# A change to a kernel

A Trainium2 kernel in raw Bass. Each change is traced through the code before it is run; then its result is given, and at the end why.

## The inputs

From the reference program:

~~~python
D_MODEL = 1024
BATCH = 1
SEQ = 512
DEPTH = 1
N_FOURIER_GROUPS = 4
FOURIER_GROUP_DIM = 128
FOURIER_WIDTH = N_FOURIER_GROUPS * FOURIER_GROUP_DIM
DIL_PATTERNS = ((128, 1), (512, 4), (2048, 16))
N_DIL_GROUPS = 3
HEADS_PER_DIL_GROUP = 4
DIL_HEAD_DIM = 64
DIL_HEADS = N_DIL_GROUPS * HEADS_PER_DIL_GROUP
DIL_WIDTH = DIL_HEADS * DIL_HEAD_DIM
DIL_OUT_WIDTH = HEADS_PER_DIL_GROUP * DIL_HEAD_DIM
MEM_LEN = 256
MEM_HEADS = 4
MEM_HEAD_DIM = 128
MEM_WIDTH = MEM_HEADS * MEM_HEAD_DIM
N_BRANCHES = 3
COL_A_END = FOURIER_WIDTH
COL_B_END = COL_A_END + 3 * DIL_WIDTH
COL_C_END = COL_B_END + MEM_WIDTH
COL_TOTAL = COL_C_END + N_BRANCHES * D_MODEL
REL_BUCKETS = 32
REL_MAX_DIST = 1024
PEER_HEADS = 8
PEER_KEYS = 128
PEER_EXPERTS = PEER_KEYS * PEER_KEYS
PEER_QUERY_DIM = 128
PEER_HALF = PEER_QUERY_DIM // 2
PEER_TOPK = 16
PEER_CHUNK = 128
ALPHA = (2.0 * DEPTH) ** 0.25
BETA = (8.0 * DEPTH) ** -0.25
LN_EPS = 1e-5
NEG_INF = -1e30
_drawn_inputs = setup_inputs
def setup_inputs(seed: int = 0) -> dict:
    key = jax.random.key(seed)
    ks = jax.random.split(key, 24)
    f32 = jnp.float32
    def nrm(k, shape, scale):
        return jax.random.normal(k, shape, f32) * scale
    return {
        "x": nrm(ks[0], (BATCH, SEQ, D_MODEL), 1.0),
        "mem": nrm(ks[1], (BATCH, MEM_LEN, D_MODEL), 1.0),
        "rel_bias": nrm(ks[2], (REL_BUCKETS, DIL_HEADS), 0.5),
        "ln0_g": 1.0 + nrm(ks[3], (D_MODEL,), 0.02),
        "ln0_b": nrm(ks[4], (D_MODEL,), 0.02),
        "w_in": nrm(ks[5], (DEPTH, D_MODEL, COL_TOTAL), D_MODEL ** -0.5),
        "b_in": nrm(ks[6], (DEPTH, COL_TOTAL), 0.02),
        "w_a": nrm(ks[7], (DEPTH, FOURIER_WIDTH, D_MODEL), FOURIER_WIDTH ** -0.5),
        "w_b": nrm(ks[8], (DEPTH, DIL_OUT_WIDTH, D_MODEL), DIL_OUT_WIDTH ** -0.5),
        "w_c": nrm(ks[9], (DEPTH, MEM_WIDTH, D_MODEL), MEM_WIDTH ** -0.5),
        "w_mem_kv": nrm(ks[10], (DEPTH, D_MODEL, 2 * MEM_WIDTH), D_MODEL ** -0.5),
        "w_o": nrm(ks[11], (DEPTH, D_MODEL, D_MODEL), BETA * D_MODEL ** -0.5),
        "ln1_g": 1.0 + nrm(ks[12], (DEPTH, D_MODEL), 0.02),
        "ln1_b": nrm(ks[13], (DEPTH, D_MODEL), 0.02),
        "w_pq": nrm(ks[14], (DEPTH, D_MODEL, PEER_HEADS * PEER_QUERY_DIM), D_MODEL ** -0.5),
        "sub_keys1": nrm(ks[15], (DEPTH, PEER_KEYS, PEER_HALF), PEER_HALF ** -0.5),
        "sub_keys2": nrm(ks[16], (DEPTH, PEER_KEYS, PEER_HALF), PEER_HALF ** -0.5),
        "u_tab": nrm(ks[17], (DEPTH, PEER_EXPERTS, D_MODEL), D_MODEL ** -0.5),
        "v_tab": nrm(ks[18], (DEPTH, PEER_EXPERTS, D_MODEL), BETA),
        "ln2_g": 1.0 + nrm(ks[19], (DEPTH, D_MODEL), 0.02),
        "ln2_b": nrm(ks[20], (DEPTH, D_MODEL), 0.02),
    }
def setup_inputs(seed=0):
    import zlib
    import numpy as np
    out = dict(_drawn_inputs(seed))
    spreads = {}
    factors = {'b_in': 3.191, 'ln2_g': 2.836, 'ln2_b': 2.949}
    for name, (base, spread) in spreads.items():
        noise = np.random.default_rng([zlib.crc32(name.encode()), seed]).standard_normal(out[name].shape)
        drawn = base * np.exp(spread * noise) if base else spread * noise
        out[name] = __import__('jax').numpy.asarray(drawn.astype(out[name].dtype))
    for name, factor in factors.items():
        out[name] = (out[name] * factor).astype(out[name].dtype)
    return out
~~~

## The kernel

This version passes the check below. Parts that the changes do not touch are left out, as marked.

~~~python
from contextlib import ExitStack
import math
import numpy as np
import concourse.bass as bass
from concourse import mybir
F32 = mybir.dt.float32
F32R = mybir.dt.float32r
F16 = mybir.dt.float16
U32 = mybir.dt.uint32
U16 = mybir.dt.uint16
I32 = mybir.dt.int32
ALU = mybir.AluOpType
ACT = mybir.ActivationFunctionType
AX = mybir.AxisListType
P = 128
D = 1024
SEQ = 512
TILES = SEQ // P
EVEN, ODD = SEQ // 2 + 1, SEQ // 2 - 1
GT = 2
GW = GT * P
DK = D // P
MEM = 256
CHUNK = 256
RING = 4
LATE_RING = 3
BANKS = 8
BUCKETS = 32
DIL_HEADS = 4
HD = 64
DELTAS = 2 * P
TABLES = 2 * TILES - 1 + 2
BETA_CUTS = [0, 512, 1024, 1536, 1792, 2048, 2304]
BETA_GROUP = [0, 0, 0, 0, 1, 2]
SCALE_B = HD ** -0.5
SCALE_C = 128 ** -0.5
ALPHA = 2.0 ** 0.25
EPS = 1e-5
RSQRT_GUESS = float(0x5F3759DF)
HEADS = 8
TOPK = 16
KEYS = 128
LOWEST = -3.0e38
GROUPS = ((0,), (1, 2, 3))
WIDTHS = tuple(len(tiles) * P for tiles in GROUPS)
GATHER = (0, 1)
DENSE = (2, 3)
DN = len(DENSE) * HEADS
GN = len(GATHER) * HEADS
STEPS = DN + GN
ROWS = 5
TAB_RING = 3
KEY_ROWS = KEYS
CHUNKS = 2
CW = KEYS // CHUNKS
BT = 8
BI = 4
BATCHES = GW // BT
LAG = TOPK + 9
PAIRS_IN = GN * TOPK + LAG
TOP_AT = 6
GATE_UP = 2.0 ** 15
ACT_LAG = 2
YO_PAIRS, TAIL_PAIRS = 54, 64
TOP_PAIRS = 42
NORM_PAIRS = 6
REST_PAIRS = 13
SHARE_AFTER = 5
STEP_PAIR = 2
TOP_ROWS, TOP_COLS = 4, 4
CANDS = TOP_ROWS * TOPK + (TOPK - TOP_ROWS) * TOP_COLS
KEY_BITS, ROW_BITS = 7, 11
X_PAIRS = (9, 0)
V_PAIRS = (92, PAIRS_IN - TAIL_PAIRS - NORM_PAIRS - TOP_PAIRS - REST_PAIRS - sum(X_PAIRS) - 92)
SUM_FROM = TAIL_PAIRS + NORM_PAIRS + TOP_PAIRS + REST_PAIRS - LAG
SUMMED = range(SUM_FROM, SUM_FROM + X_PAIRS[0])
KEPT = 2 * BT
GRP = 8
GATED_LAG = 4
AHEAD = 4
LAST = 3
WIDE_FROM = 66
FAST = range(71, KEYS - LAST, 2)
HIGH_AHEAD, LOW_AHEAD = 3, 2
LATE_LAG = 6
OUT_CHUNKS = D // CHUNK
AHEAD_AT = {BATCHES // 8 + k * BATCHES // AHEAD: k for k in range(AHEAD)}
FIRST_STEPS = 4
TOP_PAIR = {40: 4, 80: 6, 108: 8, 134: 10, 166: 12, 198: 14}
YO_UNITS = 24
DOTS_UNTIL = 7
HELD, EXP_AT = 48, 51
TOP_FROM, TOP_END = 0, 56
BACK_AT = KEYS - 8
ZA, QK, VV, QC, GA = range(0, 2), range(2, 8), range(8, 11), range(11, 13), range(13, 25)
SPLIT = list(ZA) + list(QK) + list(QC)
HALF_K = DK // 2
SPLIT_X = 2 * TILES + 2
PAIRS = TILES * DIL_HEADS
BRANCH_ORDER = [(2 * jj + i, b) for jj in range(DK // 2) for b in range(3) for i in range(2)]
BRANCH_AT = {key: n for n, key in enumerate(BRANCH_ORDER)}
SIGS = 4
EARLY_GATES = 2
EARLY_NEXT = 1
EXTRA = 2
def tail_pairs(n):
    if n < YO_UNITS:
        if n < DOTS_UNTIL:
            return LAG * (n + 1) // DOTS_UNTIL
        return min(YO_PAIRS, LAG + (YO_PAIRS - LAG) * (n + 1 - DOTS_UNTIL) // (YO_UNITS - 2 - DOTS_UNTIL))
    return min(TAIL_PAIRS, YO_PAIRS + (n + 1 - YO_UNITS))
def chunk_pairs(c):
    return TAIL_PAIRS + NORM_PAIRS + TOP_PAIRS + REST_PAIRS + (X_PAIRS[0] + V_PAIRS[0] if c else 0)
def x_pairs(c, b):
    return chunk_pairs(c) + X_PAIRS[c] * b // BATCHES
def v_pairs(c, i):
    return x_pairs(c, BATCHES) + V_PAIRS[c] * i // CW
def by_vector(n):
    return n - max(0, min(n, SUMMED.stop) - SUMMED.start)
class Units:
    def __init__(self):
        self.index, self.bank, self.reader, self.ordinal, self.before = {}, {}, {}, {}, {}
        self.emptied = {"act": 0, "dve": 0}
        self.owner = [None] * BANKS
        self.turn = 0
    def add(self, key, reader, bank=None, width=1):
        if bank is None and width == 2:
            self.turn = (self.turn + self.turn % 2) % BANKS
            bank, self.turn = self.turn, (self.turn + 2) % BANKS
        if bank is None:
            bank, self.turn = self.turn, (self.turn + 1) % BANKS
        self.before[key] = {self.owner[b] for b in range(bank, bank + width)} - {None}
        for b in range(bank, bank + width):
            self.owner[b] = key
        self.index[key], self.bank[key], self.reader[key] = len(self.index), bank, reader
        self.emptied[reader] += 1
        self.ordinal[key] = self.emptied[reader]
def gate_units(g):
    gates = []
    for n in range(0, len(BRANCH_ORDER), 2):
        two = BRANCH_ORDER[n:n + 2]
        gates += [(("G", g, j, b), "act") for j, b in two] + [(("Yo", g, j, b), "dve") for j, b in two]
    return gates
def out_units(g):
    return [(("WO", g, c, r), "dve") for c in range(4) for r in range(len(GROUPS[g]))]
def score_units(g, n):
    return [(("SC", g, n), "act")]
def score_tiles(g):
    return DENSE + GROUPS[1][0:1] if g else GROUPS[0]
def query_units(g):
    out = [(("h1T", tile, q), "act") for tile in GROUPS[g] for q in range(2)]
    for n in range(HEADS):
        out.append((("Q", g, n), "act"))
        if n >= 1:
            out += score_units(g, n - 1)
    return out + score_units(g, HEADS - 1)
def tail_units():
    first, second = gate_units(0), gate_units(1)
    return (first + out_units(0) + second[:EARLY_NEXT] + query_units(0) + second[EARLY_NEXT:] + out_units(1)
            + query_units(1))
def dense_units():
# ... lines 162 to 170 left out
    for e in range(KEYS):
        out.append((("V", e), None))
        if CW + AHEAD + e < KEYS:
            out.append((("S", CW + AHEAD + e), "act"))
    return out
def plan():
# ... lines 177 to 223 left out
    for key, reader in dense_units():
        if key[0] == "S":
            u.add(key, reader, bank=key[1] % 2 + (6 if CW <= key[1] < CW + AHEAD else 0))
        elif key[0] == "X":
            u.add(key, reader, bank=2 + 2 * (key[1] % 2), width=2)
        elif key[0] == "ET":
            u.add(key, reader, bank=6 + key[1])
    return u
def chunk_of(key):
    what, g = key[0:2]
    if what == "h1T":
        return None
    if what == "G":
        return "in", GA[0] + 4 * key[3] + key[2] // 2, g
    if what == "Yo":
        return "abc"[key[3]], key[2] // 2, g
    if what == "WO":
        return "o", key[2], g
    return ("pq", key[2] // 2, g) if what == "Q" else None
def chunk_plan():
    c = []
    for n in range(4):
        c.append((("kv", n), ("kT", 2 * n + 1) if n < 2 else ("vm", n - 2, 1)))
    for n in list(ZA) + list(QK):
        c.append((("in", n), ("z", 2 * n + 1)))
    for n in QC:
# ... lines 250 to 253 left out
    for key, _ in tail_units():
        if chunk_of(key) is not None:
            final[chunk_of(key)] = key
    c += list(final.items())
    late = next(i for i, (key, _) in enumerate(c) if key == ("in", GA[0], 1))
    out, loads = [], {}
    held = {RING + j: ("S0", PAIRS - 1) for j in range(EXTRA)}
    for i, (key, last) in enumerate(c):
        if i < late:
            slot = i % RING
        elif i < late + EXTRA:
            slot = RING + i - late
        else:
            slot = (i - late - 1) % LATE_RING
        loads[slot] = loads.get(slot, 0) + 1
        out.append((key, last, slot, held.get(slot), 16 * loads[slot]))
        held[slot] = last
    return out, late
def build(nc, x, mem, rel_bias, ln0_g, ln0_b, w_in, b_in, w_a, w_b, w_c, w_mem_kv, w_o,
          ln1_g, ln1_b, w_pq, sub_keys1, sub_keys2, u_tab, v_tab, ln2_g, ln2_b,
          c_onehot, c_mask, c_chan, c_cos, c_sin, u_cols, out):
    beta_dram = nc.dram_tensor("beta_rows", [DIL_HEADS * TABLES, DELTAS], F32).ap()
    beta_copies = nc.dram_tensor("beta_copies", [DIL_HEADS * TABLES, P, DELTAS], F32).ap()
    gates_kept = nc.dram_tensor("gates_kept", [CW // GRP, P, GW // KEPT, GRP * KEPT], F32).ap()
    h_kept = nc.dram_tensor("h_kept", [P, GT * D], F32).ap()
    tile_rows = lambda t: t[0].rearrange("(m r) d -> r m d", r=TILES)
    x_rows, out_rows = tile_rows(x), tile_rows(out)
    units, (chunks, late) = plan(), chunk_plan()
    chunk_at = {c[0]: c for c in chunks}
    ctx = ExitStack()
    with ctx:
        def sb(name, shape, dt=F32):
            return ctx.enter_context(nc.sbuf_tensor(name, shape, dt))
        def sem(name):
            return ctx.enter_context(nc.semaphore(name))
        K = 256
        def parts_at(name, kb, size, k):
            with nc.sbuf_tensor(f"below_{name}", [P, kb * K], F32), nc.sbuf_tensor(name, [P, size * K], F32R) as t:
                return t[:].rearrange("p (k n) -> p k n", k=k)
        hT_high = [parts_at(f"hT_high{kb}", kb, 8, 4) for kb in (32, 178)]
        hT_low = parts_at("hT_low", 90, 16, DK)
        w_high = [[parts_at(f"w_high{kb}", kb, 4, 4) for kb in halves]
                  for halves in ((66, 70), (130, 134), (84, 152), (60, 156))]
        v_high = parts_at("v_high", 178, 8, 2)
        v_low = parts_at("v_low", 144, 24, 2 * TAB_RING)
        a_high = parts_at("a_high", 100, 4, 4)
        a_low = parts_at("a_low", 170, 4, 4)
        w_low = [parts_at(f"w_low{slot}", kb, 8, DK) for slot, kb in enumerate((40, 48, 162, 170))]
        arena = sb("arena", [P, 186 * K])
        def at(kb, size):
            return arena[:, kb * K:(kb + size) * K]
        h = at(0, 16).rearrange("p (r d) -> p r d", r=TILES)
        hT = at(16, 16).rearrange("p (k s) -> p k s", k=DK)
        gains = at(32, 8).rearrange("p (a d) -> p a d", a=2)
        slot01 = at(40, 16).rearrange("p (s k n) -> p s k n", s=2, k=DK)
        o_0 = at(56, 5).rearrange("p (k s) -> p k s", k=10)
        merged = at(66, 12).rearrange("p (k s) -> p k s", k=DK)
        sig = at(78, 6).rearrange("p (b s) -> p b s", b=SIGS)
        part = at(84, 3).rearrange("p (b s) -> p b s", b=2)
        qT = at(61, 3).rearrange("p (b s) -> p b s", b=2)
        scores = [at(170, 16).rearrange("p (s k) -> p s k", s=GN), at(88, 16).rearrange("p (s k) -> p s k", s=DN)]
        u_ring = at(104, 4 * ROWS).rearrange("p (j d) -> p j d", j=ROWS)
        v_ring = at(124, 4 * ROWS).rearrange("p (j d) -> p j d", j=ROWS)
        ut_ring = at(144, 4 * TAB_RING).rearrange("p (j k e) -> p j k e", j=TAB_RING, k=DK)
        vt_ring = at(156, 4 * TAB_RING).rearrange("p (j d) -> p j d", j=TAB_RING)
        acts = at(40, 64).rearrange("p (e t) -> p e t", e=CW)
        y_acc = hT[:, :, 0:P]
        ahead = hT[:, :, P:2 * P].rearrange("p (e r) t -> p e r t", e=AHEAD)
        onehots = arena[:, 8 * K:16 * K].bitcast(F16)
        hots = onehots.rearrange("p (b g x e t) -> p b g x e t", b=2, g=BT // BI, x=2, t=BI)
        hotg_1 = sb("hotg_1", [P, 2 * KEYS * BT], F16)
        hotg = [t.rearrange("p (g i e t) -> p g i e t", g=BT // BI, i=2, t=BI)
                for t in (vt_ring[:, TAB_RING - 1, :].bitcast(F16), hotg_1[:])]
        kept = at(170, 8).rearrange("p (j e t) -> p j e t", j=2, t=KEPT)
        gates_back = [t.rearrange("p (q e t) -> p q e t", e=GRP, t=KEPT) for t in (at(8, 8), at(170, 8))]
        slot23 = at(162, 16).rearrange("p (s k n) -> p s k n", s=2, k=DK)
        slot45 = at(124, 16).rearrange("p (s k n) -> p s k n", s=2, k=DK)
        o_1 = at(146, 15).rearrange("p (k s) -> p k s", k=10)
# ... lines 332 to 352 left out
        KK = sb("KK", [P, 2 * P])
# ... lines 354 to 386 left out
        ps = ctx.enter_context(nc.psum_tensor("ps", [P, BANKS, 512], F32))
# ... lines 388 to 403 left out
        u_used, v_used = sem("u_used"), sem("v_used")
        ut_landed = [sem(f"ut_landed{j}") for j in range(TAB_RING)]
        vt_landed = [sem(f"vt_landed{j}") for j in range(2 * TAB_RING)]
        vt_used = sem("vt_used")
        expert_ready, best_ready, gate_ready = sem("expert_ready"), sem("best_ready"), sem("gate_ready")
        logits_ready, exps_ready = sem("logits_ready"), sem("exps_ready")
# ... lines 410 to 413 left out
        gates_landed, regated = [sem(f"gates_landed{j}") for j in range(2)], sem("regated")
        h_out, h_in, h_scaled = sem("h_out"), sem("h_in"), sem("h_scaled")
        out_ready, out_stored = sem("out_ready"), sem("out_stored")
        v_high_ready, v_low_ready = sem("v_high_ready"), sem("v_low_ready")
        y_full = sem("y_full")
        def bank(key, lo=0, hi=512):
            return ps[:, units.bank[key], lo:hi]
        def two_banks(key, lo, hi):
            b = units.bank[key]
            return ps[:, b:b + 2, :].rearrange("p a b -> p (a b)")[:, lo:hi]
        def wait_full(eng, key):
            eng.wait_ge(full, units.index[key] + 1)
        def wait_done(eng, key):
            eng.wait_ge(emptied[units.reader[key]], units.ordinal[key])
        def tokens(g):
            return slice(GROUPS[g][0] * P, GROUPS[g][0] * P + WIDTHS[g])
        def attended_of(r):
            return o[0] if r == 0 else o[1][:, :, (r - 1) * P:r * P]
        def query(g, n):
            return qT[:, (g * HEADS + n) % 2, 0:WIDTHS[g]]
        def score_of(s):
            g, i = divmod(s, DN)
            return scores[g][:, i, :]
        def v_turn(e):
            if e < WIDE_FROM:
                return e % TAB_RING, e // TAB_RING, e - TAB_RING
            turn, j = divmod(e - WIDE_FROM, 2 * TAB_RING)
            if j >= TAB_RING:
                return j, turn, e - 2 * TAB_RING if turn else None
            return j, WIDE_FROM // TAB_RING + turn, e - 2 * TAB_RING if turn else e - TAB_RING
        def v_place(e):
            j = v_turn(e)[0]
            return vt_ring[:, j, :] if j < TAB_RING else ut_ring[:, j - TAB_RING].rearrange("p k e -> p (k e)")
        def v_parts(e):
            j = v_turn(e)[0]
            return v_high[:, FAST.index(e) % 2, :], v_low[:, j + TAB_RING if j < TAB_RING else j - TAB_RING, :]
        def a_parts(e):
            return a_high[:, FAST.index(e) % 4, :], a_low[:, FAST.index(e) % 4, :]
        def act_slot(e):
            return e if e < CW else e - CW - AHEAD
        def landed_at(n):
            return 16 * (n // ROWS + 1)
        def ring_place(slot):
            return (slot01, slot23, slot45)[slot // 2][:, slot % 2]
        def split_chunk(n):
            slot = chunk_at["in", n][2]
            high = w_high[1 + n if n in ZA else (n - QK[0]) % 2 if n in QK else n - QC[0] + 2]
            return high, slot01[:, slot] if slot < 2 else slot23[:, slot - 2], w_low[slot]
        def quads(ap):
            return ap.rearrange("p (a b) -> p a b", a=4)
        block = ctx.enter_context(nc.Block())
        @block.sync
        def _(sp):
            row = lambda a: a.rearrange("(a n) -> a n", a=1).broadcast_to([P, D])
            sp.dma_start(mem_sb, mem[0].rearrange("(m p) d -> p m d", p=P)).then_inc(mem_in, 16)
            def load(i):
                key, _, slot, before, _ = chunks[i]
                what, n = key[0:2]
                if before is not None:
                    wait_full(sp, before)
                dst = ring_place(slot)
                w = {"kv": w_mem_kv, "in": w_in, "a": w_a, "b": w_b, "c": w_c, "o": w_o, "pq": w_pq}[what]
                sp.dma_start(dst[:, 0:w.shape[2], :], w[n]).then_inc(ring_in[slot], 16)
            load(0)
            load(1)
            for r in range(TILES):
                sp.dma_start(h[:, r, :], x_rows[r]).then_inc(x_in, 16)
            for i in range(2, 8):
                load(i)
# ... lines 483 to 498 left out
            for i in range(EXTRA):
                load(late + i)
            for i in list(range(late - 4, late)) + list(range(late + EXTRA, len(chunks))):
                load(i)
            wait_full(sp, ("Yo", 1, DK - 1, 2))
            def u_table(e):
                if e >= TAB_RING:
                    wait_full(sp, ("S", e - TAB_RING))
                sp.dma_start(ut_ring[:, e % TAB_RING], u_cols[e]).then_inc(ut_landed[e % TAB_RING], 16)
            def v_table(e):
                j, _, before = v_turn(e)
                if before is None:
                    wait_full(sp, ("S", KEYS - 1))
                elif before >= 0:
                    sp.wait_ge(vt_used, before + 1)
                sp.dma_start(v_place(e), v_tab[0, e * KEYS:(e + 1) * KEYS, :]).then_inc(vt_landed[j], 16)
            for e in range(TAB_RING):
                u_table(e)
            sp.wait_ge(h1_ready, TILES)
# ... lines 518 to 520 left out
            wait_full(sp, ("Q", 1, HEADS - 1))
            for e in range(TAB_RING - 1):
                v_table(e)
            for e in range(TAB_RING, CW + TAB_RING):
                u_table(e)
            for q in range(GW // KEPT):
# ... lines 527 to 529 left out
                for b in range(q * KEPT // BT, (q + 1) * KEPT // BT):
                    if b in AHEAD_AT:
                        u_table(CW + AHEAD_AT[b] + TAB_RING)
            wait_full(sp, ("X", BATCHES - 1))
            v_table(TAB_RING - 1)
            def gates_in(j):
                if j >= 2:
                    sp.wait_ge(regated, j - 1)
                sp.dma_start(gates_back[j % 2].rearrange("p q e t -> p q (e t)"), gates_kept[j]).then_inc(gates_landed[j % 2], 16)
            for j in range(2):
                sp.wait_ge(gates_out[j], 16 * (GW // KEPT // 2))
            for e in range(TAB_RING, KEYS):
                if e == BACK_AT:
                    sp.wait_ge(u_used, GN * TOPK)
                    sp.wait_ge(h_out, 16)
                    sp.dma_start(h_back, h_kept.rearrange("p (r d) -> p r d", r=GT)).then_inc(h_in, 16)
                v_table(e)
                if CW + AHEAD + e < KEYS:
                    u_table(CW + AHEAD + e)
                if e < 2 + TAB_RING:
                    gates_in(e - TAB_RING)
                elif e % GRP == GRP - 1 and 2 * GRP < e < CW + 2:
                    gates_in(e // GRP)
            for n, t in enumerate(GATHER):
# ... lines 554 to 589 left out
            def u_row(s, k):
                n = s * TOPK + k
                if n >= ROWS:
                    pool.wait_ge(u_used, n - ROWS + 1)
                nc.gpsimd.indirect_dma_start(
                    out=u_ring[:, n % ROWS, :], out_offset=None, in_=u_tab[0],
                    in_offset=bass.IndirectOffsetOnAxis(ap=experts[:, s, k:k + 1], axis=0)
                    ).then_inc(u_landed[n % ROWS], 16)
            def v_row(s, k):
                n = s * TOPK + k
                if n >= ROWS:
                    if n - ROWS in SUMMED:
                        pool.wait_ge(v_summed, n - ROWS - SUMMED.start + 1)
                    else:
                        pool.wait_ge(v_used, by_vector(n - ROWS) + 1)
                nc.gpsimd.indirect_dma_start(
                    out=v_ring[:, n % ROWS, :], out_offset=None, in_=v_tab[0],
                    in_offset=bass.IndirectOffsetOnAxis(ap=experts[:, s, k:k + 1], axis=0)
                    ).then_inc(v_landed[n % ROWS], 16)
# ... lines 609 to 619 left out
        def _(pe):
            def begin(key):
                for k in sorted(units.before[key], key=lambda k: units.index[k]):
                    wait_done(pe, k)
            def chunk(key):
                _, _, slot, _, value = chunk_at[key]
                pe.wait_ge(ring_in[slot], value)
                return ring_place(slot)
            def mm(dst, lhsT, rhs, start, stop):
                return nc.tensor.matmul(dst, lhsT, rhs, start=start, stop=stop, skip_group_check=True)
            def product(key, dst, pairs):
                begin(key)
                for n, (lhsT, rhs) in enumerate(pairs):
                    last = mm(dst, lhsT, rhs, n == 0, n == len(pairs) - 1)
                last.then_inc(full, 1)
            def transposes(key, srcs):
                begin(key)
                for n, src in enumerate(srcs):
                    last = nc.tensor.transpose(bank(key, n * P, (n + 1) * P), src, ident[:])
                last.then_inc(full, 1)
# ... lines 640 to 669 left out
            def split_terms(n, k):
                high, _, low = split_chunk(n // 2)
                cols = slice((n % 2) * P, (n % 2 + 1) * P)
                w_h, w_l, x_h, x_l = high[k // HALF_K][:, k % HALF_K, cols], low[:, k, cols], \
                    hT_high[k // HALF_K][:, k % HALF_K, :], hT_low[:, k, :]
                return (w_h, x_l), (w_h, x_h), (w_l, x_h)
            def project_by_halves(n):
                key = ("z", n)
                begin(key)
                for half in (1, 0):
                    pe.wait_ge(split_ready, SPLIT_X + 2 if n // 2 else SPLIT_X // (1 + half))
                    for k in range(HALF_K * half, HALF_K * (half + 1)):
                        for i, (w, x) in enumerate(split_terms(n, k)):
                            last = mm(bank(key), w, x, half == 1 and k == HALF_K and i == 0,
                                      half == 0 and k == HALF_K - 1 and i == 2)
                last.then_inc(full, 1)
# ... lines 686 to 707 left out
            def project_split(n):
                pe.wait_ge(split_ready, SPLIT_X + 2 * SPLIT.index(n // 2))
                product(("z", n), bank(("z", n)), [term for k in range(DK) for term in split_terms(n, k)])
            for n in list(range(4, 16)) + list(range(22, 26)):
                project_split(n)
            wait_done(pe, ("z", 25))
            def raw_scores(i):
                r, hd = divmod(i, DIL_HEADS)
                key = ("S0", i)
                begin(key)
                rows = slice(HD * (hd % 2), HD * (hd % 2) + HD)
                toks = slice(r * P, (r + 1) * P)
                mm(two_banks(key, 768, 1024), zT[:, 12 + hd, toks], kT[:, hd, :], True, True)
                mm(two_banks(key, 0, 512), zT[rows, hd // 2, toks], zT[rows, 6 + hd // 2, :], True, True)
                for g in (1, 2):
                    last = mm(two_banks(key, 384 + 128 * g, 512 + 128 * g), zT[rows, 2 * g + hd // 2, toks],
                              zT[rows, 6 + 2 * g + hd // 2, toks], True, True)
                last.then_inc(full, 1)
# ... lines 726 to 812 left out
            def table_dots(e):
                key = ("S", e)
                pe.wait_ge(ut_landed[e % TAB_RING], 16 * (e // TAB_RING + 1))
                product(key, bank(key, 0, GW), [(ut_ring[:, e % TAB_RING, k, :], hT[:, k, GW:2 * GW]) for k in range(DK)])
            def scatter(b):
                key = ("X", b)
                pe.wait_ge(hot_ready, b + 1)
                begin(key)
                if b >= 2:
                    pe.wait_ge(spilled, b - 1)
                for t in range(BT):
                    into = ps[:, units.bank[key] + t // BI, t % BI:BI * KEYS:BI]
                    for i in range(2):
                        last = mm(into, hots[:, b % 2, t // BI, 1, :, t % BI], hotg[b % 2][:, t // BI, i, :, t % BI],
                                  i == 0, i == 1)
                last.then_inc(full, 1)
            def weigh(n):
                j = n - SUMMED.start
                if j == 0:
                    for e in range(CW - 2, CW):
                        wait_done(pe, ("S", e))
                pe.wait_ge(v_landed[n % ROWS], landed_at(n))
                pe.wait_ge(diag_ready, j + 1)
                for half in range(2):
                    last = mm(ps[:, half, :], diag[:, j % 2, :], v_ring[:, n % ROWS, half * 512:(half + 1) * 512],
                              j == 0, j == len(SUMMED) - 1)
                last.then_inc(v_summed, 1)
            def gated(e):
                if CW <= e < CW + AHEAD:
                    return ahead[:, e - CW]
                return acts[:, act_slot(e), :].rearrange("p (r t) -> p r t", r=GT)
            def table_sums(e):
# ... lines 845 to 849 left out
                if e in FAST:
                    pe.wait_ge(v_low_ready, 2 * (FAST.index(e) + 1))
                    (v_h, v_l), (a_h, a_l) = v_parts(e), a_parts(e)
                    for r in range(GT):
                        toks = slice(r * P, (r + 1) * P)
                        for half in range(2):
                            cols = slice(half * 512, (half + 1) * 512)
                            for a, v in ((a_h, v_l), (a_h, v_h), (a_l, v_h)):
                                last = mm(y_ps[:, r, cols], a[:, toks], v[:, cols], False, False)
                    last.then_inc(vt_used, 1)
                    return
                pe.wait_ge(vt_landed[v_turn(e)[0]], 16 * (v_turn(e)[1] + 1))
                for r in range(GT):
                    for half in range(2):
                        last = table_sum(e, r, half)
                last.then_inc(vt_used, 1)
            def table_sum(e, r, half):
                return mm(y_ps[:, r, half * 512:(half + 1) * 512], gated(e)[:, r],
                          v_place(e)[:, half * 512:(half + 1) * 512], e == 0, e == KEYS - 1)
            def last_sums():
                for e in range(KEYS - LAST, KEYS):
                    pe.wait_ge(vt_landed[v_turn(e)[0]], 16 * (v_turn(e)[1] + 1))
                for r in range(GT):
                    for half in range(2):
                        for e in range(KEYS - LAST, KEYS):
                            last = table_sum(e, r, half)
                        last.then_inc(y_full, 1)
# ... lines 877 to 897 left out
        def _(sca):
            done = emptied["act"]
            def take(key, dst, src, func=ACT.Copy, **kw):
                wait_full(sca, key)
                nc.scalar.activation(dst, src, func, **kw).then_inc(done, 1)
            for m in range(2):
# ... lines 904 to 907 left out
            def high_weights(n):
                _, _, slot, _, value = chunk_at["in", n]
                sca.wait_ge(ring_in[slot], value)
                high, whole, _ = split_chunk(n)
                for half in (1, 0):
                    nc.scalar.activation(high[half], whole[:, HALF_K * half:HALF_K * (half + 1), :], ACT.Copy
                                         ).then_inc(high_ready, 1)
            def high_inputs(r, half):
                wait_done(sca, ("h0T", r, half))
                nc.scalar.activation(hT_high[half][:, :, r * P:(r + 1) * P],
                                     hT[:, HALF_K * half:HALF_K * (half + 1), r * P:(r + 1) * P], ACT.Copy
                                     ).then_inc(high_ready, 1)
# ... lines 920 to 924 left out
            take(("bT",), bT[:], bank(("bT",), 0, 50))
            wait_done(sca, ("bT",))
            for r in range(TILES):
                for q in range(2):
                    take(("h0T", r, q), hT[:, 4 * q:4 * q + 4, r * P:(r + 1) * P], quads(bank(("h0T", r, q))))
                high_inputs(r, 1)
            sca.wait_ge(h0_ready, TILES)
            for r in range(TILES):
                high_inputs(r, 0)
            high_weights(ZA[1])
            for n in range(4):
                take(("z", n), zaT[:, n, :], bank(("z", n)), ACT.Identity, bias=bT[:, n:n + 1])
            for n in list(range(4, 16)) + list(range(22, 26)):
                place = n - 4 if n < 16 else n - 10
                take(("z", n), zT[:, place, :], bank(("z", n)), ACT.Identity, bias=bT[:, n:n + 1])
            def exps(i):
                sca.wait_ge(nm_ready, i + 1)
                if i >= 2:
                    wait_full(sca, ("T1", i - 2))
                key = ("S0", i)
                nc.scalar.activation(prob[:, i % 2, 0:768], prob[:, i % 2, 0:768], ACT.Exp, scale=SCALE_B,
                                     bias=nm[:, i % 2, 0:1], accum_out=sums[:, i % 2, 0:1]).then_inc(exp_ready, 1)
                nc.scalar.activation(prob[:, i % 2, 768:1024], two_banks(key, 768, 1024), ACT.Exp, scale=SCALE_C,
                                     bias=nm[:, i % 2, 1:2], accum_out=sums[:, i % 2, 1:2]).then_inc(done, 1)
            exps(0)
            for i in range(PAIRS):
                if i + 1 < PAIRS:
                    exps(i + 1)
                if i >= 2:
                    wait_full(sca, ("O", i - 2))
                take(("T0", i), probT[:, i % 2, 0:4, :], quads(bank(("T0", i))))
            def tail_unit(key):
                what, g = key[0:2]
                if what == "G":
                    j, b = key[2:]
                    at_n = BRANCH_AT[j, b]
                    if at_n >= SIGS or g >= 1:
                        wait_done(sca, ("Yo", g - (at_n < SIGS)) + BRANCH_ORDER[at_n - SIGS])
                    n = 2 * GA[0] + 8 * b + j
                    take(key, sig[:, at_n % SIGS, 0:WIDTHS[g]], bank(key, 0, WIDTHS[g]), ACT.Sigmoid, bias=bT[:, n:n + 1])
                elif what == "h1T":
                    tile, q = key[1:]
                    take(key, hT[:, 4 * q:4 * q + 4, tile * P:(tile + 1) * P], quads(bank(key)))
                elif what == "Q":
                    n = key[2]
                    if n >= 2:
                        wait_full(sca, score_units(g, n - 2)[-1][0])
                    elif g >= 1:
                        wait_full(sca, score_units(g - 1, HEADS - 2 + n)[-1][0])
                    take(key, query(g, n), bank(key, 0, WIDTHS[g]))
                elif what == "SC":
                    n = key[2]
                    halves = two_banks(key, 0, 1024).rearrange("p (x k) -> p x k", x=2)
                    if g == 1:
                        wait_full(sca, key)
                        for r in range(GT):
                            nc.scalar.activation(scores[1][:, r * HEADS + n, :].rearrange("p (x k) -> p x k", x=2),
# ... lines 982 to 985 left out
            def gates_of(s):
                sca.wait_ge(best_ready, s // STEP_PAIR + 1)
                nc.scalar.activation(gate[:, s, :], best[:, s, :], ACT.Exp, bias=neg_max[:, s:s + 1],
                                     accum_out=gate_sum[:, s:s + 1]).then_inc(gate_ready, 1)
            def activate(s):
                sca.wait_ge(u_used, (s + 1) * TOPK)
                nc.scalar.activation(act[:, s % 2, :], dots[:, s % 2, :], ACT.Gelu).then_inc(act_ready, 1)
            def after_pairs(lo, hi):
                for p in range(lo, hi):
                    s, k = divmod(p, TOPK)
                    if k == TOPK - 1 and s < GN:
                        activate(s)
                    if p in TOP_PAIR:
                        for s in range(TOP_PAIR[p], TOP_PAIR[p] + STEP_PAIR):
                            gates_of(s)
            def table_acts(e):
                if CW <= e < CW + AHEAD:
                    take(("S", e), ahead[:, e - CW],
                         bank(("S", e), 0, GW).rearrange("p (r t) -> p r t", r=GT), ACT.Gelu)
                    return
                if e >= CW:
                    sca.wait_ge(vt_used, act_slot(e) + 1)
                take(("S", e), acts[:, act_slot(e), :], bank(("S", e), 0, GW), ACT.Gelu)
            def diagonal(n):
                j, (s, k) = n - SUMMED.start, divmod(n, TOPK)
                sca.wait_ge(coef_ready, s + 1)
                if j >= 2:
                    sca.wait_ge(v_summed, j - 1)
                nc.scalar.activation(diag[:, j % 2, :], ident[:], ACT.Copy, scale=coef[:, s % 2, k:k + 1]
                                     ).then_inc(diag_ready, 1)
            def spill(b):
                key, (q, i) = ("X", b), divmod(b, KEPT // BT)
                wait_done(sca, key)
                if q >= 2:
                    sca.wait_ge(gates_out[q % 2], 16 * (q // 2))
                bk = units.bank[key]
                nc.scalar.activation(kept[:, q % 2, :, i * BT:(i + 1) * BT].rearrange("p e (k t) -> p k e t", k=2),
                                     ps[:, bk:bk + 2, 4 * CW:8 * CW].rearrange("p k (e t) -> p k e t", t=4),
                                     ACT.Copy).then_inc(spilled, 1)
            def high_parts(e):
                f, (j, turn, _) = FAST.index(e), v_turn(e)
                sca.wait_ge(vt_landed[j], 16 * (turn + 1))
                if f >= 2:
                    sca.wait_ge(vt_used, FAST[f - 2] + 1)
                nc.scalar.activation(v_parts(e)[0], v_place(e), ACT.Copy).then_inc(v_high_ready, 1)
                sca.wait_ge(regated, (e - CW) // GRP + 1)
                nc.scalar.activation(a_parts(e)[0], acts[:, act_slot(e), :], ACT.Copy).then_inc(v_high_ready, 1)
            tail, n = tail_units(), 0
            for key, reader in tail:
                if reader == "act":
                    tail_unit(key)
                elif key[1] == 1:
                    if n == 1:
                        for s in range(FIRST_STEPS):
                            gates_of(s)
                    if n >= 3:
                        after_pairs(tail_pairs(n - 3), tail_pairs(n - 2))
                    n += 1
            after_pairs(tail_pairs(n - 3), TAIL_PAIRS + NORM_PAIRS)
            top_pairs = lambda e: TAIL_PAIRS + NORM_PAIRS + min(TOP_PAIRS, max(0, e - TOP_FROM) * TOP_PAIRS // (TOP_END - TOP_FROM))
            rest_pairs = lambda e: top_pairs(CW) + REST_PAIRS * max(0, e - TOP_END) // (CW - TOP_END)
            for e in range(CW):
                if e == EXP_AT:
                    sca.wait_ge(logits_ready, 1)
                    nc.scalar.activation(gate[:, GN:STEPS, :], gate[:, GN:STEPS, :], ACT.Exp).then_inc(exps_ready, 1)
                table_acts(e)
                after_pairs(top_pairs(e), top_pairs(e + 1))
                after_pairs(rest_pairs(e), rest_pairs(e + 1))
            after_pairs(rest_pairs(CW), chunk_pairs(0))
            for b in range(BATCHES):
                spill(b)
                if b in AHEAD_AT:
                    table_acts(CW + AHEAD_AT[b])
                after_pairs(x_pairs(0, b), x_pairs(0, b + 1))
                for p in range(x_pairs(0, b), x_pairs(0, b + 1)):
                    diagonal(p - LAG)
            for c in range(CHUNKS):
                for i in range(CW):
                    if c + 1 < CHUNKS and CW + AHEAD + i < KEYS:
                        table_acts(CW + AHEAD + i)
                    lag = LATE_LAG if c else ACT_LAG
                    if c * CW + i + HIGH_AHEAD in FAST and c:
                        high_parts(c * CW + i + HIGH_AHEAD)
                    after_pairs(v_pairs(c, max(0, i - lag)), v_pairs(c, max(0, i + 1 - lag)))
                after_pairs(v_pairs(c, CW - lag), v_pairs(c, CW))
            sca.wait_ge(h_in, 16)
            nc.scalar.activation(h_back, h_back, ACT.Copy, scale=ALPHA).then_inc(h_scaled, 1)
        @block.vector
        def _(dve):
            done = emptied["dve"]
            class Chain:
                def __init__(self, base):
                    self.base, self.n = base, 0
                def value(self):
                    return self.base + self.n
                def add(self, *ins):
                    for x in ins:
                        x.then_inc(dve_step, 1)
                        self.n += 1
                def wait(self):
                    dve.wait_ge(dve_step, self.value())
                def link(self, *ins):
                    self.add(*ins)
                    self.wait()
            c = Chain(0)
            def column_stats(x, i, j, parts):
                width = D // parts
                c.add(nc.vector.bn_stats(stats[:, i, j, :], x[:, j * width:(j + 1) * width]))
# ... lines 1094 to 1110 left out
            def normalised(x, r, cols, ready):
                c.link(nc.vector.scalar_tensor_tensor(
                    out=x[:, cols], in0=x[:, cols], scalar=moments[:, r, 0:1], in1=gains[:, 0, cols],
                    op0=ALU.subtract, op1=ALU.mult))
                nc.vector.scalar_tensor_tensor(
                    out=x[:, cols], in0=x[:, cols], scalar=rs[:, 4, r:r + 1], in1=gains[:, 1, cols],
                    op0=ALU.mult, op1=ALU.add).then_inc(ready, 1)
            def layer_norm(x, tiles, landed, value, ready):
                for i, r in enumerate(tiles):
                    for j in range(2):
                        column_stats(x(r), i, j, 2)
                c.wait()
                inverse_deviations(tiles, 2)
                dve.wait_ge(landed, value)
                for r in tiles:
                    normalised(x(r), r, slice(0, D), ready)
            h_tile = lambda r: h[:, r, :]
            dve.wait_ge(x_in, 16 * TILES)
            layer_norm(h_tile, list(range(TILES)), gain_in, 32, h0_ready)
            wait_full(dve, ("KK",))
            dve.wait_ge(consts, 7)
            nc.vector.tensor_copy(KK[0:HD, 0:P], bank(("KK",), 0, P)[0:HD])
            nc.vector.tensor_copy(KK[HD:P, P:2 * P], bank(("KK",), 0, P)[HD:P]).then_inc(done, 1)
            def split(x, high, low):
                c.link(nc.vector.tensor_copy(high, x))
                nc.vector.tensor_tensor(low, x, high.bitcast(F32), ALU.subtract).then_inc(split_ready, 1)
            def split_weights(n):
                _, _, slot, _, value = chunk_at["in", n]
                dve.wait_ge(ring_in[slot], value)
                if QK[2] <= n <= QK[-1]:
                    wait_full(dve, ("z", 2 * (n - 2) + 1))
                high, whole, low = split_chunk(n)
                for i in range(2):
                    rows = slice(4 * i, 4 * i + 4)
                    split(whole[:, rows, :], high[i], low[:, rows, :])
            def low_weights(n, half, highs):
                high, whole, low = split_chunk(n)
                rows = slice(HALF_K * half, HALF_K * (half + 1))
                dve.wait_ge(high_ready, highs)
                nc.vector.tensor_tensor(low[:, rows, :], whole[:, rows, :], high[half].bitcast(F32), ALU.subtract
                                        ).then_inc(split_ready, 1)
            def low_inputs(r, half, highs):
                rows, toks = slice(HALF_K * half, HALF_K * (half + 1)), slice(r * P, (r + 1) * P)
                dve.wait_ge(high_ready, highs)
                nc.vector.tensor_tensor(hT_low[:, rows, toks], hT[:, rows, toks],
                                        hT_high[half][:, :, toks].bitcast(F32), ALU.subtract
                                        ).then_inc(split_ready, 1)
# ... lines 1158 to 1215 left out
            def normalise(i):
                wait_done(dve, ("S0", i))
                dve.wait_ge(exp_ready, i + 1)
                c.link(nc.vector.reciprocal(rinv[:, i % 2, :], sums[:, i % 2, :]))
                nc.vector.tensor_scalar(prob[:, i % 2, 0:768], prob[:, i % 2, 0:768], rinv[:, i % 2, 0:1], None,
                                        ALU.mult)
                nc.vector.tensor_scalar(prob[:, i % 2, 768:1024], prob[:, i % 2, 768:1024], rinv[:, i % 2, 1:2],
                                        None, ALU.mult).then_inc(prob_ready, 1)
            def take_attended(i):
                r, hd = divmod(i, DIL_HEADS)
                key = ("O", i)
                wait_full(dve, key)
                rows = slice(HD * (hd % 2), HD * (hd % 2) + HD)
                nc.vector.tensor_copy(attended_of(r)[rows, 4 + hd // 2, :], bank(key, 0, P)[rows])
                nc.vector.tensor_copy(attended_of(r)[:, 6 + hd, :], bank(key, P, 2 * P)).then_inc(done, 1)
# ... lines 1231 to 1287 left out
            def first_norm(g):
                c.wait()
                inverse_deviations(list(GROUPS[g]), OUT_CHUNKS)
                dve.wait_ge(gain_in, 64)
                for r in GROUPS[g]:
                    normalised(h_tile(r), r, slice(0, D), h1_ready)
# ... lines 1294 to 1369 left out
            def logits():
                mine = slice(GN, STEPS)
                c.wait()
                raw = keys_raw.rearrange("p n x k -> p (n x k)")
                c.link(nc.vector.tensor_scalar(raw, raw, KEYS - 1, None, ALU.bitwise_and))
                c.add(nc.vector.tensor_copy(keys_of.rearrange("p x n k -> p n x k"), keys_raw))
                nc.vector.tensor_tensor(gate[:, mine, :], best[:, mine, :],
                                        best[:, mine, 0:1].broadcast_to([P, DN, TOPK]), ALU.subtract
                                        ).then_inc(logits_ready, 1)
            def shares():
                mine = slice(GN, STEPS)
                dve.wait_ge(exps_ready, 1)
                c.link(nc.vector.tensor_reduce(gate_sum[:, mine], gate[:, mine, :], AX.X, ALU.add))
                c.link(nc.vector.reciprocal(gate_inv[:, mine], gate_sum[:, mine]))
                nc.vector.tensor_tensor(gate[:, mine, :], gate[:, mine, :],
                                        gate_inv[:, mine].unsqueeze(2).broadcast_to([P, DN, TOPK]), ALU.mult
                                        ).then_inc(shares_ready, 1)
# ... lines 1387 to 1403 left out
            def dot(s, k):
                n = s * TOPK + k
                if k == 0 and s >= 2:
                    dve.wait_ge(act_ready, s - 1)
                dve.wait_ge(u_landed[n % ROWS], landed_at(n))
                row = u_ring[:, n % ROWS, :]
                nc.vector.tensor_tensor_reduce(row, row, h[:, GATHER[s // HEADS], :], 1.0, 0.0, ALU.mult, ALU.add,
                                               dots[:, s % 2, k:k + 1]).then_inc(u_used, 1)
            def coefficient(s):
                dve.wait_ge(gate_ready, s + 1)
                c.link(nc.vector.reciprocal(gate_inv[:, s:s + 1], gate_sum[:, s:s + 1]))
                dve.wait_ge(act_ready, s + 1)
                read = [n for n in SUMMED if n // TOPK <= s - 2]
                if read:
                    dve.wait_ge(diag_ready, len(read))
                nc.vector.scalar_tensor_tensor(
                    out=coef[:, s % 2, :], in0=gate[:, s, :], scalar=gate_inv[:, s:s + 1],
                    in1=act[:, s % 2, :], op0=ALU.mult, op1=ALU.mult).then_inc(coef_ready, 1)
                dve.wait_ge(coef_ready, s + 1)
            def weigh(s, k):
                n = s * TOPK + k
                dve.wait_ge(v_landed[n % ROWS], landed_at(n))
                row = v_ring[:, n % ROWS, :].rearrange("p (a b) -> p a b", a=DK)
                by = coef[:, s % 2, k:k + 1]
                if n % (HEADS * TOPK) == 0:
                    nc.vector.tensor_scalar(y_acc, row, by, None, ALU.mult).then_inc(v_used, 1)
                else:
                    dve.wait_ge(v_used, by_vector(n))
                    nc.vector.scalar_tensor_tensor(out=y_acc, in0=row, scalar=by, in1=y_acc, op0=ALU.mult,
                                                   op1=ALU.add).then_inc(v_used, 1)
            def gathered_norm(i):
                t = GATHER[i]
                dve.wait_ge(v_used, by_vector((i + 1) * HEADS * TOPK))
                parts_of = h[:, t, :].rearrange("p (a b) -> p a b", a=DK)
                c.link(nc.vector.scalar_tensor_tensor(out=parts_of, in0=parts_of, scalar=ALPHA, in1=y_acc,
                                                      op0=ALU.mult, op1=ALU.add))
                layer_norm(h_tile, [t], ln2_in, 32, out_ready)
# ... lines 1441 to 1458 left out
            def take_spread(b):
                key = ("X", b)
                wait_full(dve, key)
                if b == 0:
                    wait_done(dve, ("S", CW - 1))
                mine = acts[:, :, b * BT:(b + 1) * BT].rearrange("p e (k t) -> p k e t", k=2)
                bk = units.bank[key]
                nc.vector.tensor_tensor(mine, ps[:, bk:bk + 2, 0:4 * CW].rearrange("p k (e t) -> p k e t", t=4),
                                        mine, ALU.mult).then_inc(done, 1)
            def low_parts(e):
                f = FAST.index(e)
                (v_h, v_l), (a_h, a_l) = v_parts(e), a_parts(e)
                dve.wait_ge(v_high_ready, 2 * (f + 1))
                nc.vector.tensor_tensor(v_l, v_place(e), v_h.bitcast(F32), ALU.subtract).then_inc(v_low_ready, 1)
                mine = acts[:, act_slot(e), :]
                nc.vector.tensor_tensor(a_l, mine, a_h.bitcast(F32), ALU.subtract).then_inc(v_low_ready, 1)
            def regate(j):
                wait_done(dve, ("S", CW + (j + 1) * GRP - 1))
                dve.wait_ge(gates_landed[j % 2], 16 * (j // 2 + 1))
                n = AHEAD if j == 0 else 0
                if j == 0:
                    for r in range(GT):
                        mine = ahead[:, :, r].rearrange("p e (q t) -> p q e t", t=KEPT)
                        nc.vector.tensor_tensor(mine, mine, gates_back[0][:, r * P // KEPT:(r + 1) * P // KEPT, 0:AHEAD],
                                                ALU.mult)
                at = act_slot(CW + j * GRP + n)
                mine = acts[:, at:at + GRP - n, :].rearrange("p e (q t) -> p q e t", t=KEPT)
                nc.vector.tensor_tensor(mine, mine, gates_back[j % 2][:, :, n:GRP], ALU.mult).then_inc(regated, 1)
# ... lines 1487 to 1544 left out
def t5_bucket(rel):
    half, exact = BUCKETS // 2, BUCKETS // 4
    n = np.abs(rel)
    nf = np.maximum(n, 1).astype(np.float32)
    large = exact + (np.log(nf / exact) / np.float32(math.log(1024 / exact)) * (half - exact)).astype(np.int32)
    return np.where(rel > 0, half, 0) + np.where(n < exact, n, np.minimum(large, half - 1))
# ... lines 1551 to 1579 left out
_INS = ["x", "mem", "rel_bias", "ln0_g", "ln0_b", "w_in", "b_in", "w_a", "w_b", "w_c", "w_mem_kv", "w_o",
        "ln1_g", "ln1_b", "w_pq", "sub_keys1", "sub_keys2", "u_tab", "v_tab", "ln2_g", "ln2_b"]
def by_chunk(w):
    rows, cols = w.shape[1:]
    return np.ascontiguousarray(w[0].reshape(rows // P, P, cols // CHUNK, CHUNK).transpose(2, 1, 0, 3))
def kernel(**inputs):
# ... lines 1586 to 1594 left out
    for name, a in {**given, **chunked, **shape_constants(), "u_cols": u_cols}.items():
        arrays[f"in_{name}_dram"] = a
        args[name] = nc.dram_tensor(f"in_{name}_dram", a.shape, _mybir.dt.from_np(a.dtype), kind="ExternalInput").ap()
    args["out"] = nc.dram_tensor("out_0_dram", (1, SEQ, D), F32, kind="ExternalOutput").ap()
# ... lines 1599 to 1602 left out
~~~

## The check

Each version is built for the chip and then run in the instruction-level simulator with its race detector on. The run must end, and the outputs must be finite and agree with the reference within bounds. A version can fail by a data race, a semaphore race, a deadlock, NaN or inf, wrong values, a read of memory that it has not written, or a refusal by the build. The simulator fills memory that was never written with NaN and refuses most reads of bytes that still belong to an earlier tile.

## Change 1, to the kernel above

~~~diff
--- before.py
+++ after.py
@@ -80,7 +80,10 @@
 AHEAD = 4
 LAST = 3
 WIDE_FROM = 66
-FAST = range(71, KEYS - LAST, 2)
+DENSE_FROM = 92
+FAST = list(range(71, DENSE_FROM, 2)) + list(range(DENSE_FROM, KEYS - LAST))
+SPARSE = FAST.index(DENSE_FROM)
+HIGH_PLACES = 4
 HIGH_AHEAD, LOW_AHEAD = 3, 2
 LATE_LAG = 6
 OUT_CHUNKS = D // CHUNK
@@ -295,6 +298,7 @@
         w_high = [[parts_at(f"w_high{kb}", kb, 4, 4) for kb in halves]
                   for halves in ((66, 70), (130, 134), (84, 152), (60, 156))]
         v_high = parts_at("v_high", 178, 8, 2)
+        v_high_wide = [parts_at(f"v_high_wide{kb}", kb, 8, 2) for kb in (40, 48)]
         v_low = parts_at("v_low", 144, 24, 2 * TAB_RING)
         a_high = parts_at("a_high", 100, 4, 4)
         a_low = parts_at("a_low", 170, 4, 4)
@@ -446,7 +450,9 @@
             return vt_ring[:, j, :] if j < TAB_RING else ut_ring[:, j - TAB_RING].rearrange("p k e -> p (k e)")
         def v_parts(e):
             j = v_turn(e)[0]
-            return v_high[:, FAST.index(e) % 2, :], v_low[:, j + TAB_RING if j < TAB_RING else j - TAB_RING, :]
+            f = FAST.index(e)
+            high = v_high[:, f % 2, :] if f < SPARSE else v_high_wide[(f - SPARSE) % HIGH_PLACES // 2][:, (f - SPARSE) % 2, :]
+            return high, v_low[:, j + TAB_RING if j < TAB_RING else j - TAB_RING, :]
         def a_parts(e):
             return a_high[:, FAST.index(e) % 4, :], a_low[:, FAST.index(e) % 4, :]
         def act_slot(e):
@@ -1025,8 +1031,10 @@
             def high_parts(e):
                 f, (j, turn, _) = FAST.index(e), v_turn(e)
                 sca.wait_ge(vt_landed[j], 16 * (turn + 1))
-                if f >= 2:
+                if 2 <= f < SPARSE:
                     sca.wait_ge(vt_used, FAST[f - 2] + 1)
+                elif f >= SPARSE:
+                    sca.wait_ge(vt_used, FAST[f - HIGH_PLACES] + 1)
                 nc.scalar.activation(v_parts(e)[0], v_place(e), ACT.Copy).then_inc(v_high_ready, 1)
                 sca.wait_ge(regated, (e - CW) // GRP + 1)
                 nc.scalar.activation(a_parts(e)[0], acts[:, act_slot(e), :], ACT.Copy).then_inc(v_high_ready, 1)
~~~

### Trace

1. Hunks in diff order.
 - Hunk 1: `FAST` becomes a list of 71, 73, ..., 91 and then 92, 93, ..., 124. `SPARSE` is the index of 92, and `HIGH_PLACES = 4`.
 - Hunk 2: `v_high_wide` adds two F32R views of 8 KiB per partition, at KiB 40 and 48.
 - Hunk 3: `v_parts` takes the high half from `v_high` for f < SPARSE and otherwise from four places in `v_high_wide`. The low half is as before.
 - Hunk 4: `high_parts` waits `vt_used` at `FAST[f - 2] + 1` for 2 <= f < SPARSE, and at `FAST[f - HIGH_PLACES] + 1` above.

2. List and index values. `range(71, 92, 2)` gives 71..91, which is 11 entries. `range(92, 125)` gives 33, so there are 44 entries with no repeat, and `FAST.index(92)` = 11 = SPARSE. Before, there were 27 entries. The printed uses are `in FAST`, `FAST.index` and `FAST[...]`, and a list accepts all three. The vector engine's main loop, where `low_parts` is called, lies in lines left out. No printed use needs a range attribute such as `.stop`.

3. The new views. `parts_at(..., kb, 8, 2)` allocates 8*256 F32R elements viewed as `p (k n)` with k=2, so one place is 1024 elements, the width of `v_place(e)`. Place selection: `(f - SPARSE) % HIGH_PLACES // 2` parses left to right. f=11 gives view 0 half 0, f=12 view 0 half 1, f=13 view 1 half 0, f=14 view 1 half 1, f=15 view 0 half 0 again, and f=43 (e=124) has 32%4=0, so view 0 half 0. In range. The two buffers below are released on exit, and KiB 40..56 lies inside the 186 KiB arena, so no space grows.

4. Who owns KiB 40..56? `acts = at(40, 64)` has CW=64 slots of GW=256 floats, 1 KiB each, so the new views are acts slots 0..15. `act_slot(e)` puts e=0..15 there, then e=68..83 (e-68). Question: is slot 15 still needed when e=92 is split?
 The scalar engine waits `vt_used >= FAST[7] + 1` = 86 before writing for f=11. `table_sums` increments `vt_used` once per e, on its last matmul, for both branches. Matmuls complete in program order, as the Trainium skill states for TensorE, so 86 means the sums of e=0..85 are complete. Slots 0..15 had their last matmul reader at e=82 (e=83 is in `FAST`, and its sum reads `a_high` and `a_low`).
 The next waits are 88 (f=12, FAST[8]=87), 90 and 92, all higher. Closed for the matmul readers.

5. Other users of those slots. `table_acts(68..83)` writes them on the scalar engine, and the vector engine's `regate` multiplies them. A fast sum of e=71..83 waits `v_low_ready >= 2*(f+1)`. That follows `low_parts`, which follows `v_high_ready >= 2*(f+1)`, which follows `high_parts`' wait on `regated`.
 For e=83, `(83 - 64)//8 + 1` = 3, so `regate(2)` (e=80..87) has completed. The earlier regates are on the same engine, in order, and lower values of `regated` come first. Their completion is thus behind `vt_used` >= 86. The vector engine's reads of slots 3..15 in `low_parts` finish before their sums for the same reason, and the scalar reads for `a_high` do too.
 No later `table_acts` returns to slots 0..15: e=84..127 use 16..59. `slot01` and `w_low` slots 0 and 1 are projection-time weights there, already under acts before this phase. Lines 332 to 352 are left out, so a definition there that uses KiB 40..56 late cannot be excluded; the printed users are clear.

6. Reuse of a wide place. f=15 (e=96) writes the place of f=11 (e=92). Its wait is `FAST[11] + 1` = 93, so the sum of e=92, the last reader of that v_h, is done. Its other reader, `low_parts(92)`, precedes that sum by `v_low_ready`. Middle: f=30 (e=111) waits FAST[26]+1 = 108, and the place last held e=107. Last: f=43 (e=124) waits FAST[39]+1 = 121, with e=120 held before. Every reuse closes.

7. Did the looser wait loosen another buffer? `a_parts` cycles f % 4 over both `a_high` and `a_low`, so the previous holder is f-4. In the dense part the wait covers exactly f-4. Boundary: f=11 uses a-place 3, last held by f=7 (e=85), and the wait is 86. f=14 uses place 2, last held by f=10 (e=91), and the wait is 92.
 `a_low` is written by the vector engine after `v_high_ready >= 2*(f+1)`, whose second increment comes after that scalar wait, so it is ordered too. `a_high` at KiB 100..104 is acts slots 60..63, which only e=60..63 use. Closed.

8. The low half. `v_low` starts at KiB 144. For j<3 its index j+3 is the bytes of `vt_ring[j]`, and for j>=3 its index j-3 is those of `ut_ring[j-3]`. Each low half therefore overwrites its own v row. Now consecutive e split in place: e=92 has (92-66)%6=2, e=93 has 3, e=94 has 4, all distinct over six turns.
 Does anything read the raw row after the overwrite? The fast branch of `table_sums` reads only `v_h`, `v_l`, `a_h` and `a_l`. `v_table` for the next holder waits `vt_used >= before + 1` with before = e-6, so e=98 overwrites e=92's row after its sum. The subtraction has matching extents in and out. Closed.

9. Semaphore counts. `high_parts` is called when `c * CW + i + 3 in FAST` with c=1, so e runs from 67 to 130 and hits all 44 entries in order, adding 2 each. The waits `2 * (f + 1)` match, up to 88. `low_parts` adds 2 per entry on `v_low_ready` and PE waits `2*(FAST.index(e)+1)`. For `vt_landed[j]`, e=92 has divmod(26, 6) = (4, 2): j=2 <3, turn = 66//3 + 4 = 26, wait 16*27 = 432. Slot 2 held 22 entries (2, 5, ..., 65), then 68, 74, 80 and 86, and 92 is the 27th. The next load into j waits for this sum, so no later increment can meet the wait.

10. Cycles. At scalar iteration i (c=1) the split of e=67+i in steady state waits for the sum of e-4 = 63+i. That sum needs `high_parts(63+i)`, called at i-4, and `low_parts(63+i)`, which `LOW_AHEAD = 2` suggests is called at vector iteration i-3. The row of e needs the sum of e-6, which is weaker. The reverse edge, the vector engine's wait for `v_high_ready` of 66+i, needs scalar iteration i-1, whose own needs reach back to vector iteration i-4.
 Gelu: `activate(s)` lags six iterations behind its dots. `coefficient(s)` comes about ten pairs later, and V_PAIRS[1] = 281-64-6-42-13-9-92 = 55 pairs over 64 iterations makes that nearly twelve iterations. Both edges point backwards, so no cycle appears, subject to the left-out vector loop.

11. End of the range. e=125..127 go to `last_sums`, which uses plain `table_sum` on rows not in FAST, so unsplit rows are read raw. For e=92..124 `gated(e)` would be an acts slot, since e >= 68, and `a_parts` sources the same slot. Values: each fast sum is a_h·v_l + a_h·v_h + a_l·v_h, which leaves only a_l·v_l out. 33 instead of 16 of the entries from 92 on use this form, and the dropped term is second order.

12. `h_back` is loaded at `BACK_AT` = 120 after `u_used` reaches GN*TOPK; its address is left out. The wait on `u_used` points to bytes of the gathered-row ring at KiB 104, outside 40..56, though no printed line proves it.

13. Forecast: no printed line yields a fault. The riskiest new access is the first scalar write of `v_high_wide` over acts slots 0..15. It is closed by `sca.wait_ge(vt_used, FAST[f - HIGH_PLACES] + 1)` with value 86, past the last user e=83. What remains is the left-out vector loop and the addresses in lines 332 to 352. A pass is expected.

Verdict before the run: it passes the check (chance of passing: 87 in 100).

### Result

The version passed the check. It also gave the right result on a Trainium2 chip.

## Why change 1 passed

A near version failed with a data race:

~~~text
RaceCondition: Single-core race (core 0)
WRITE(a_high) without proper synchronization with prior op READ(a_high) which is DVE instruction #2085, but this WRITE is only synchronized with DVE instructions through #2080.
Prior Instruction I-13127 : DVE TensorTensor out=[dt.float32r@a_low_set+256:[[1024, 128], [1, 256]]] in=[dt.float32@arena_set+15616:[[47616, 128], [1, 256]], dt.float32@a_high_set+256:[[1024, 128], [1, 256]]] op=AluOpType.subtract  update:S[v_low_ready]++1
[cut]
~~~

From that version to this one:

~~~diff
--- before.py
+++ after.py
@@ -1034,7 +1034,5 @@
                 if 2 <= f < SPARSE:
                     sca.wait_ge(vt_used, FAST[f - 2] + 1)
-                elif SPARSE <= f < SPARSE + HIGH_PLACES:
-                    sca.wait_ge(vt_used, CW + AHEAD + 4 * HIGH_PLACES)
-                elif f >= SPARSE + HIGH_PLACES:
+                elif f >= SPARSE:
                     sca.wait_ge(vt_used, FAST[f - HIGH_PLACES] + 1)
                 nc.scalar.activation(v_parts(e)[0], v_place(e), ACT.Copy).then_inc(v_high_ready, 1)
~~~

The easiest place to break is not the new buffer but `a_high`, still four places, `FAST.index(e) % 4`. Every write there needs the entry four back to be finished. `sca.wait_ge(vt_used, FAST[f - HIGH_PLACES] + 1)` asks for that: the sum of that entry follows its `low_parts` read through `v_low_ready`, so one wait frees both the `v_high_wide` place and the `a_high` place. That rule comes from the code.

The near version gave f = 11 to 14 the fixed value `CW + AHEAD + 4 * HIGH_PLACES` = 84. That frees acts slots 0..15 for `v_high_wide`, but not `a_high`. The message's read is at `a_high` offset 256, place 1, with arena offset 15616 = 10240 + 21 * 256, acts slot 21: e=89, f=9. The write is likely f=13, e=94, which the message does not name.

The landing wait on the row of e orders it only behind `vt_used` e - 5. That covers the entry needed for f=11 (87 against 86) and f=12 (88 against 88), but for f=13 gives 89 where 90 is needed. The passing line waits for 90 there.

The trace in hindsight. The forecast was right. Step 7 decided it: it asked whether the looser wait loosened another buffer and checked the f-4 holder at the boundary, "wait is 86" for f=11 and 92 for f=14. Steps 4 and 6 close the new places with values 86, 88, 90, 92, 93, 108 and 121, which recount correctly. 

The vector loop in step 10 and the addresses in steps 5 and 12 rested on left-out lines; step 12's link from `u_used` to the address of `h_back` is a guess. The pass settles that the run ends and that the checker finds no race at those addresses.

To carry over. When a wait that guards the reuse of one buffer is changed, check every other buffer written behind that same wait: here the wait for `v_high_wide` is also the wait for the four places of `a_high`, so the first entries after the switch need the sum of the entry four back.
